# A change to a kernel

A Trainium2 kernel in raw Bass. Each change is traced through the code before it is run; then its result is given, and at the end why.

## The inputs

From the reference program:

~~~python
D_MODEL = 1024
BATCH = 1
SEQ = 256
DEPTH = 1
CHUNK = 64
RET_HEADS = 4
RET_DK = 128
RET_DV = 256
RET_QK_WIDTH = RET_HEADS * RET_DK
RET_V_WIDTH = RET_HEADS * RET_DV
LRU_WIDTH = 1024
LRU_BLOCKS = 4
LRU_BLOCK = LRU_WIDTH // LRU_BLOCKS
LRU_CONV = 4
LRU_C = 8.0
LRU_MIN_RAD = 0.9
LRU_MAX_RAD = 0.999
D_FF = 3 * D_MODEL
FFN_CONV = 3
ROPE_BASE = 10000.0
RMS_EPS = 1e-6
GN_EPS = 1e-6
IN_SIZES = (RET_QK_WIDTH, RET_QK_WIDTH, RET_V_WIDTH, RET_V_WIDTH,
            LRU_WIDTH, LRU_WIDTH, D_MODEL, D_MODEL)
D_IN = sum(IN_SIZES)
SPLIT_POINTS = tuple(sum(IN_SIZES[:i + 1]) for i in range(len(IN_SIZES) - 1))
DEPTH_2 = 2
D_MIX = D_MODEL
GLA_HEADS = 4
GLA_DV = 64
GLA_DK = GLA_DV // 2
GLA_GATE_RANK = 16
GLA_TAU = 16.0
GLA_CHUNK = 64
CONV_CH = D_MIX // 4
CONV_WIDTH = 31
SWA_Q_HEADS = 8
SWA_KV_HEADS = 2
SWA_HEAD_DIM = 64
SWA_WINDOW = 128
SWA_BLOCK = 128
D_FF_2 = 2816
LN_EPS = 1e-5
_drawn_inputs = setup_inputs
def setup_inputs(seed=0):
    out = dict(first_inputs(seed))
    for name, value in second_inputs(seed + 1).items():
        if name != "x":
            out[name + "_2"] = value
    return out
def setup_inputs(seed=0):
    import zlib
    import numpy as np
    out = dict(_drawn_inputs(seed))
    spreads = {}
    factors = {'merge_gate_b': 8.0,
     'ret_gn_w': 4.042,
     'lru_b_r': 52.164,
     'lru_b_i': 29.375,
     'ffn_conv_b': 2.881,
     'conv_ln_b_2': 3.617,
     'lru_conv_b': 3.187,
     'norm2_w': 2.786}
    for name, (base, spread) in spreads.items():
        noise = np.random.default_rng([zlib.crc32(name.encode()), seed]).standard_normal(out[name].shape)
        drawn = base * np.exp(spread * noise) if base else spread * noise
        out[name] = __import__('jax').numpy.asarray(drawn.astype(out[name].dtype))
    for name, factor in factors.items():
        out[name] = (out[name] * factor).astype(out[name].dtype)
    return out
~~~

## The kernel

This version passes the check below. Parts that the changes do not touch are left out, as marked.

~~~python
from contextlib import ExitStack
import numpy as np
import concourse.bass as bass
from concourse import mybir
F32 = mybir.dt.float32
F32R = mybir.dt.float32r
I32 = mybir.dt.int32
U8 = mybir.dt.uint8
ACT = mybir.ActivationFunctionType
ALU = mybir.AluOpType
AX = mybir.AxisListType.X
P = 128
T = 256
TT = T // P
D = 1024
KT = D // P
UC = 256
FT = UC // P
NS = 3
# ... lines 20 to 23 left out
SWH, SWD = 8, 64
GH, GDK, GDV = 4, 32, 64
TAPS = 31
RING = 4
LEV = 8
RMS_EPS = 1e-6
# ... lines 30 to 40 left out
U1_END = U1_DOWN + 12
# ... lines 42 to 60 left out
ST_RVAR, ST_1 = range(2)
# ... lines 62 to 65 left out
HELD = 3
SHARED = (20, 10)
SUM_TAPS = [(f, tap) for f in range(2) for tap in range(SHARED[f])]
SUM_AT = [n - f - 1 for n, (f, tap) in enumerate(SUM_TAPS)]
# ... lines 70 to 76 stand in the diff
    both, last = units[:-HELD], units[-HELD:]
    return [(c, t) for c in both for t in range(TT)] + [(c, t) for t in range(TT) for c in last]
def head_passes(units):
    first, both = units[:HELD], units[HELD:]
    return [(c, t) for t in range(TT) for c in first] + [(c, t) for c in both for t in range(TT)]
def pass_counts():
# ... lines 83 to 85 left out
    order += tail_passes(range(U1_DOWN, U1_END))
    for l in range(LAYERS):
        c = U1_END + UL * l
# ... lines 89 to 95 left out
(N_LRU, N_IN, N_UP1, N_F, N_L) = (-2, -1, 0, 1, 2)
# ... lines 97 to 123 left out
        after = (a[:, None] > mid[None, :]) & (a[:, None] <= a[None, :])
        before = (a[:, None] > a[None, :]) & (a[:, None] <= mid[None, :])
# ... lines 126 to 139 left out
    names, at, parts = {}, 0, []
# ... lines 141 to 149 left out
def after(eng, s, n, e=0):
# ... lines 151 to 154 left out
def build(nc, io, out):
    with ExitStack() as ctx:
        def sb(name, shape, dt=F32, scope=ctx):
            return scope.enter_context(nc.sbuf_tensor(name, shape, dt))
        def sem(name):
            return ctx.enter_context(nc.semaphore(name))
        x_t = sb("x_t", [P, TT, D])
# ... lines 162 to 177 left out
        raw = [sb(f"raw{s}", [P, KT, UC]) for s in range(NS)]
        w_hi = [sb(f"w_hi{s}", [P, KT, UC], F32R) for s in range(NS)]
        w_lo = [sb(f"w_lo{s}", [P, KT, UC], F32R) for s in range(NS)]
# ... lines 181 to 187 left out
        var8, rstd8 = sb("var8", [P, 8]), sb("rstd8", [P, 8])
# ... lines 189 to 236 left out
        up = sb("up", [P, 2, T + TAPS - 1], scope=m2)
# ... lines 238 to 250 left out
        ks, v_t = sq2[:, 0, :], sq2[:, 1, :]
        stream = [ctx.enter_context(nc.psum_tensor(f"stream{n}", [P, 512], F32)) for n in range(3)]
        psm = ctx.enter_context(nc.psum_tensor("psm", [P, 4, 512], F32))
        ps7 = ctx.enter_context(nc.psum_tensor("ps7", [P, 512], F32))
        raw_loaded = [sem(f"raw_loaded{s}") for s in range(NS)]
        w_hi_ready, w_split, w_half_split, unit_used = (sem(n) for n in (
            "w_hi_ready", "w_split", "w_half_split", "unit_used"))
        rg_done, group_evac = sem("rg_done"), sem("group_evac")
        psm_full, psm_free, ps7_full, ps7_free, stat_full = (sem(n) for n in (
# ... lines 260 to 269 left out
        var8_ready, rstd8_ready = sem("var8_ready"), sem("rstd8_ready")
# ... lines 271 to 314 left out
        def _(sp):
            def fill(c, halves):
                s = c % NS
                if c >= NS:
                    sp.wait_ge(w_split, c - NS + 1)
                    if c - NS in POOL_UNITS:
                        sp.wait_ge(w_half_split, POOL_UNITS.index(c - NS) + 1)
                elif c:
                    sp.wait_ge(raw_loaded[c - 1], 32)
                for dst, src in halves(raw[s]):
                    sp.dma_start(dst, src).then_inc(raw_loaded[s], 16)
# ... lines 326 to 340 left out
            sp.dma_start(x_t[:, :, :], io["x"][0].rearrange("(t p) d -> p t d", p=P)).then_inc(x_loaded, 16)
# ... lines 342 to 390 left out
            for l in range(LAYERS):
# ... lines 392 to 399 left out
                for n in range(2):
                    col = 1296 + P * n
# ... lines 402 to 410 left out
            for t in range(TT):
                for h in range(2):
                    sp.wait_ge(x_ready, x_count(NORMS - 1, t, h))
                    sp.dma_start(out[0, t * P:t * P + P, 512 * h:512 * h + 512], halve(x_t, t, h)).then_inc(out_stored, 16)
            sp.wait_ge(out_stored, 4 * 16)
        @block.gpsimd
        def _(pool):
# ... lines 418 to 427 left out
            def half_lo(c):
                s = c % NS
                pool.wait_ge(w_hi_ready, c + 1)
                nc.gpsimd.tensor_tensor(w_lo[s][:, 4:KT, :], raw[s][:, 4:KT, :], w_hi[s][:, 4:KT, :].bitcast(F32),
                                        ALU.subtract).then_inc(w_half_split, 1)
# ... lines 433 to 440 stand in the diff
                nc.gpsimd.tensor_tensor(rstd8[:, 0:n], var8[:, 0:n], mhalf[:, 0:1].broadcast_to([P, n]),
                                        ALU.pow).then_inc(rstd8_ready, 1)
# ... lines 443 to 448 left out
            tile_roots(True, True, U1_END)
            for l in range(LAYERS):
# ... lines 451 to 454 left out
                nc.gpsimd.memset(up[:, :, 0:TAPS - 1], 0.0).then_inc(zeroed, 1)
# ... lines 456 to 479 left out
        def _(act):
# ... lines 481 to 493 left out
            def hi(c):
                if c >= TOTAL_UNITS:
                    return
                s = c % NS
                act.wait_ge(raw_loaded[s], loads(c))
                if c >= NS:
                    act.wait_ge(unit_used, USED[c - NS])
                n = 16 if c in GATE_UNITS else UC
                nc.scalar.activation(w_hi[s][:, :, 0:n], raw[s][:, :, 0:n], ACT.Copy).then_inc(w_hi_ready, 1)
# ... lines 503 to 507 left out
            def y_square(c, t, n, scale, ready=None):
                act.wait_ge(*(ready or (unit_used, DONE[c, t])))
                junk_free()
                count["y"] += 1
                nc.scalar.activation(junk[:, 0:512], y_bank(t, n), ACT.Square, scale=scale,
                                     accum_out=ms4[:, 2 * t + n:2 * t + n + 1]).then_inc(y_squared, 1)
            def x_half_square(added, t, n):
# ... lines 515 to 517 left out
                nc.scalar.activation(junk[:, 0:512], halve(x_t, t, n), ACT.Square, scale=1 / 32,
                                     accum_out=ms4[:, 2 * t + n:2 * t + n + 1]).then_inc(y_squared, 1)
            def x_square(i, t, scale):
                act.wait_ge(x_ready, x_count(i, t, 1))
                junk_free()
# ... lines 523 to 531 stand in the diff
                                                   scale=vecs[:, group, col + k:col + k + 1])
                    ins.then_inc(a_hi_ready, 1)
            def operand_hi(dst, src, ready, used=0):
                act.wait_ge(*ready)
                if used:
                    act.wait_ge(unit_used, USED[used - 1])
                nc.scalar.activation(dst, src, ACT.Copy).then_inc(op_hi_ready, 1)
# ... lines 539 to 543 left out
            for t in range(TT):
                nc.scalar.activation(x_scrap[:, t, :], x_t[:, t, :], ACT.Square,
# ... lines 546 to 565 left out
            nc.scalar.activation(sin2[:, :], ang[:, 0, :], ACT.Sin, scale=const("sgn")).then_inc(trig_ready, 1)
            act.wait_ge(ang_ready, 2)
            nc.scalar.activation(cos2[:, :], ang[:, 1, :], ACT.Sin).then_inc(trig_ready, 1)
            for u in range(4, 12):
                hi(u + 2)
                if u == 8:
                    act.wait_ge(lam_arg, 1)
                    nc.scalar.activation(sp_t[:, 1, :], sp_t[:, 0, :], ACT.Exp, scale=-1.0).then_inc(lam_exp, 1)
            act.wait_ge(group_evac, 12)
            act.wait_ge(rot_done, 1)
            for k in range(KT):
                nc.scalar.activation(xc[:, k, :], xl[:, k, 3:3 + T], ACT.Identity,
                                     bias=vecs[:, 0, V1["lconv_b"] + k:V1["lconv_b"] + k + 1],
                                     scale=vecs[:, 0, V1["lconv_w"] + 24 + k:V1["lconv_w"] + 25 + k]).then_inc(lru_conv0, 1)
# ... lines 580 to 584 left out
            for n in range(4):
# ... lines 586 to 588 left out
                nc.scalar.activation(g_ret[:, 2 * n:2 * n + 2, :], pair2(stream[u % 3][:, :]), ACT.Tanh,
                                     scale=0.5).then_inc(act_gate, 1)
# ... lines 591 to 593 left out
            for n in range(8):
# ... lines 595 to 601 left out
                dst = la if n < 4 else i_gate
                for f in range(2):
                    k = 2 * (n % 4) + f
                    col = 8 * (n // 4) + k
                    nc.scalar.activation(dst[:, k, :], stream[g % 3][:, f * T:f * T + T], ACT.Tanh,
                                         bias=half_b[:, col:col + 1], scale=0.5).then_inc(act_gate, 1)
# ... lines 608 to 610 left out
            for n in range(8):
# ... lines 612 to 616 left out
                dst = ga if n < 4 else gb
                for f in range(2):
                    k = 2 * (n % 4) + f
                    col = 16 + 8 * (n // 4) + k
                    nc.scalar.activation(dst[:, k, :], stream[g % 3][:, f * T:f * T + T], ACT.Tanh,
                                         bias=half_b[:, col:col + 1], scale=0.5).then_inc(act_gate, 1)
                if n == 0:
                    act.wait_ge(ge_cube, 1)
                    nc.scalar.activation(gel[:, :, :], gel[:, :, :], ACT.Tanh, scale=SQ2PI * GELU_C).then_inc(ge_th, 1)
# ... lines 626 to 652 left out
            def gelu_tanh(j):
                act.wait_ge(cube_ready, j + 1)
                nc.scalar.activation(th[:, j % 3, :], cub[:, j % 3, :], ACT.Tanh, scale=SQ2PI * GELU_C).then_inc(th_ready, 1)
            for j in range(NF1):
                act.wait_ge(unit_used, USED[U1_UP + j])
                nc.scalar.activation(cg[:, j % 3, :], stream[(G1_UP + j) % 3][:, 0:T], ACT.Identity,
                                     bias=vecs[:, 1, V1B["fconv_b"] + j:V1B["fconv_b"] + j + 1],
                                     scale=vecs[:, 1, V1B["fconv_w"] + 2 * NF1 + j:V1B["fconv_w"] + 2 * NF1 + j + 1]
# ... lines 661 to 672 left out
            x_half_square(5, 0, 0)
            x_half_square(6, 1, 0)
            for d in range(6, 9):
# ... lines 676 to 685 stand in the diff
            def ffn(c0, f):
                def pair_hi(g):
                    act.wait_ge(ht_full, NG * f + g + 1)
                    nc.scalar.activation(h_hi[:, 2 * g:2 * g + 2, :], pair2(h_bank(g)), ACT.Copy).then_inc(h_hi_ready, 1)
                for j in range(NF2):
                    g = j // 2
                    if j % 2:
                        for t in range(TT):
                            act.wait_ge(unit_used, DONE[c0 + j, t])
                            act.wait_ge(rstd_ready, root_count(norm_of(f), False, t))
                            nc.scalar.activation(th_t[:, 2 * (g % 2) + t, :], up_bank(g, t)[:, 0:UC], ACT.Tanh,
                                                 scale=rs4[:, 2 + t:3 + t]).then_inc(th_ready, 1)
# ... lines 698 to 705 left out
                for t in range(TT):
                    y_square(c0 + NF2 + 5, t, 0, 1 / 16)
                for d in range(6, 9):
                    hi(c0 + NF2 + d + 3)
# ... lines 710 to 733 stand in the diff
                psm0, ps70, op0 = PSM_1 + PSM_L * l, PS7_1 + PS7_L * l, 7 + 2 * l
                ffn(c0, 2 * l)
                cm, gm = c0 + UL_MIX, g0
                between(N_L + 3 * l, cm - 1, 1 / 16, 2 + l, 16, 1 / 32)
# ... lines 738 to 751 left out
                def tap_products(first, to):
                    act.wait_ge(up_ready, l + 1)
                    for n in range(first, to):
                        f, tap = SUM_TAPS[n]
                        at = VL["conv_w"] + 2 * tap + f
                        if tap and SUM_AT[n] >= RING_N:
                            act.wait_ge(pool_tap, N_SUMS * l + SUM_AT[n] - RING_N + 1)
                        nc.scalar.activation(tap_ring[:, SUM_AT[n] % RING_N, :] if tap else tap_sum[f], up[:, f, tap:tap + T],
                                             ACT.Copy, scale=vecs[:, 2 + l, at:at + 1]).then_inc(tap_product, 1)
                act.wait_ge(unit_used, USED[cm])
                act.wait_ge(rstd_ready, root_count(N_L + 3 * l, False, 1))
                for t in range(TT):
                    ins = nc.scalar.activation(vg[:, t, :], stream[gm % 3][:, t * T:t * T + T], ACT.Identity,
                                               scale=rs4[:, 2 + t:3 + t])
# ... lines 766 to 769 left out
                link(nc.scalar.activation(lg[:, 0, :], ps7[:, 0:T], ACT.Abs))
                link(nc.scalar.activation(lg[:, 0, :], lg[:, 0, :], ACT.Exp, scale=-1.0))
# ... lines 772 to 774 left out
                for t in range(TT):
                    for m in range(2):
                        ins = nc.scalar.activation(ek[:, 0, t, 4 * m:4 * m + 4, :],
                                                   psm[:, 2 * t + m, :].rearrange("p (n i) -> p n i", n=4), ACT.Exp)
                    ins.then_inc(e_ready, 1)
                hi(cm + 6)
                act.wait_ge(group_evac, gm + 5)
                nc.scalar.activation(th2[:, :, :], th2[:, :, :], ACT.Tanh, scale=0.5).then_inc(glu_th, 1)
# ... lines 783 to 791 stand in the diff
                tap_products(14, 22)
                exponentials(0)
                tap_products(22, len(SUM_TAPS))
# ... lines 795 to 797 left out
                nc.scalar.activation(sq2[:, :, :], pair2(psm[:, 3, :]), ACT.Square).then_inc(og_sq, 1)
                nc.scalar.activation(og[:, :, :], pair2(psm[:, 3, :]), ACT.Copy).then_inc(gla_free, 1)
                turned_probabilities(0, [psm[:, m, :] for m in range(3)])
                act.wait_ge(group_evac, gm + 9)
                nc.scalar.activation(th2[:, :, :], gr[:, :, :], ACT.Tanh, scale=0.5).then_inc(gr_th, 1)
# ... lines 803 to 811 left out
                act.wait_ge(silu_in, l + 1)
                nc.scalar.activation(th2[:, :, :], yc[:, :, :], ACT.Tanh).then_inc(silu_th, 1)
                operand_hi(b_hi[:, 2:4, :], hn[:, 2:4, :], op(op0 + 2))
# ... lines 815 to 823 stand in the diff
                x_square(i, 0, 1 / 16)
                turned_hi(i, 1, 2 + l, 32)
                x_square(i, 1, 1 / 16)
                ffn(c0 + UL_UP_B, 2 * l + 1)
                if l < LAYERS - 1:
                    between(N_L + 3 * l + 2, c0 + UL - 1, 1 / 16, 3 + l, 0, 1 / 16)
                else:
                    between(N_L + 3 * l + 2, c0 + UL - 1, 1 / 16)
        @block.vector
        def _(dve):
# ... lines 834 to 839 left out
                return chain["n"]
            def link(ins):
                after(dve, dve_chain, mark(ins), chain["e"])
# ... lines 843 to 854 stand in the diff
                V.tensor_tensor(dst, src, hi_part.bitcast(F32), ALU.subtract).then_inc(op_split, 1)
            def inv_rms(p7):
                dve.wait_ge(ps7_full, p7 + 1)
                V.tensor_copy(rb[:, :], ps7[:, T:2 * T]).then_inc(ps7_free, 1)
                dve.wait_ge(ps7_free, p7 + 1)
            def normalise(group, col):
                def lo_tile(k):
                    dve.wait_ge(a_hi_ready, k + 1)
                    V.tensor_tensor(a_lo[:, k, :], hn[:, k, :], a_hi[:, k, :].bitcast(F32),
                                    ALU.subtract).then_inc(a_split, 1)
                for k in range(KT):
                    V.scalar_tensor_tensor(out=hn[:, k, :], in0=psm[:, k // 2, k % 2 * T:k % 2 * T + T],
                                           scalar=vecs[:, group, col + k:col + k + 1],
                                           in1=rb[:, :], op0=ALU.mult, op1=ALU.mult).then_inc(normed, 1)
                    if k >= 2:
# ... lines 870 to 878 stand in the diff
                        V.scalar_tensor_tensor(out=a_lo[:, k, tok], in0=bank[:, n * P:n * P + P],
                                               scalar=vecs[:, group, col + k:col + k + 1],
                                               in1=a_hi[:, k, tok].bitcast(F32), op0=ALU.mult,
                                               op1=ALU.subtract).then_inc(a_split, 1)
            def two_halves(at, t, squared, eps):
                dve.wait_ge(y_squared, squared)
                V.scalar_tensor_tensor(out=var4[:, at + t:at + t + 1], in0=ms4[:, 2 * t:2 * t + 1], scalar=eps,
                                       in1=ms4[:, 2 * t + 1:2 * t + 2], op0=ALU.add, op1=ALU.add).then_inc(var_ready, 1)
            def next_variance(i, t, eps):
                dve.wait_ge(x_squared, 2 * (i - 1) + t + 1)
                V.tensor_scalar(var4[:, 2 + t:3 + t], mp2[:, t:t + 1], eps, None, ALU.add).then_inc(var_ready, 1)
            def add_half(c, t, n):
                dve.wait_ge(unit_used, DONE[c, t])
                V.tensor_tensor(halve(x_t, t, n), halve(x_t, t, n), y_bank(t, n), ALU.add).then_inc(x_added, 1)
            def gained(t, n, squared):
                dve.wait_ge(y_squared, squared)
                return mark(V.tensor_tensor(halve(y_gain, t, n), y_bank(t, n), gain[:, 512 * n:512 * n + 512], ALU.mult))
            def residual(i, t, gained_at):
                dve.wait_ge(rstd_ready, root_count(i, True, t))
                for h in range(2):
                    dve.wait_ge(dve_chain, gained_at[h])
                    V.scalar_tensor_tensor(out=halve(x_t, t, h), in0=halve(y_gain, t, h), scalar=rs4[:, t:t + 1],
                                           in1=halve(x_t, t, h), op0=ALU.mult, op1=ALU.add).then_inc(x_ready, 1)
# ... lines 902 to 929 left out
            V.tensor_scalar(var2[:, :], ms2[:, :], 1 / D, RMS_EPS, ALU.mult, ALU.add).then_inc(var_ready, 1)
# ... lines 931 to 950 left out
            for n in range(4):
# ... lines 952 to 972 left out
                if n == 3:
# ... lines 974 to 976 left out
                    V.tensor_copy(sinks[:, :, :], ps7[:, 0:LAYERS * 16].rearrange("p (l n) -> p l n", l=LAYERS)).then_inc(ps7_free, 1)
# ... lines 978 to 1001 left out
            for n in range(4):
# ... lines 1003 to 1011 left out
                if n < 3:
                    tap = 2 - n
                    for k in range(KT):
# ... lines 1015 to 1018 left out
                        col = V1["lconv_w"] + 8 * tap + k
                        ins = V.scalar_tensor_tensor(out=xc[:, k, :], in0=xl[:, k, tap:tap + T],
                                                     scalar=vecs[:, 0, col:col + 1], in1=xc[:, k, :],
# ... lines 1022 to 1028 left out
                return tile[:, 4 * b:4 * b + 4, :].rearrange("p (h d) n -> p h d n", h=2)
            def over_halves(b):
                return psm[:, b, :].rearrange("p (h o n) -> p h o n", h=2, o=1).broadcast_to([P, 2, 2, T])
# ... lines 1032 to 1043 stand in the diff
                        ins = V.tensor_tensor(heads(o_ret, b), heads(o_ret, b), over_halves(b), ALU.mult)
                    ins.then_inc(psm_free, 1)
            for n in range(8):
# ... lines 1047 to 1066 left out
            for n in range(8):
                lo(U1_GATES + n + 2)
                dve.wait_ge(act_gate, 20 + 2 * n + 2)
                dst = (ga if n < 4 else gb)[:, 2 * (n % 4):2 * (n % 4) + 2, :]
                V.tensor_scalar(dst, dst, 0.5, 0.5, ALU.mult, ALU.add).then_inc(group_evac, 1)
# ... lines 1072 to 1089 left out
            for n in range(4):
# ... lines 1091 to 1099 left out
                dst = ga[:, 2 * n:2 * n + 2, :]
                V.tensor_tensor(dst, dst, pair2(stream[g % 3][:, :]), ALU.mult).then_inc(group_evac, 1)
            for n in range(4):
# ... lines 1103 to 1105 left out
                dst, acc = gb[:, 2 * n:2 * n + 2, :], ga[:, 2 * n:2 * n + 2, :]
                V.tensor_tensor(dst, dst, pair2(stream[g % 3][:, :]), ALU.mult).then_inc(group_evac, 1)
                dve.wait_ge(group_evac, g + 1)
                V.tensor_tensor(acc, acc, dst, ALU.add).then_inc(op_ready, 1)
# ... lines 1110 to 1115 left out
            def scaled(t):
                dve.wait_ge(rstd_ready, root_count(N_UP1, False, t))
                for h in range(2):
                    V.tensor_scalar(halve(y_gain, t, h), halve(x_t, t, h), rs4[:, 2 + t:3 + t], None, ALU.mult).then_inc(x_ready, 1)
# ... lines 1120 to 1132 left out
            def hidden_lo(j):
                dve.wait_ge(h_hi_ready, j + 1)
                V.tensor_tensor(h_lo[:, j, :], hb[:, j % 3, :], h_hi[:, j, :].bitcast(F32), ALU.subtract).then_inc(h_split, 1)
# ... lines 1136 to 1142 left out
            for j in range(NF1):
                def col(tap):
# ... lines 1145 to 1163 left out
            def final_norm(t):
                dve.wait_ge(rstd_ready, root_count(N_F, True, t))
                for h in range(2):
                    V.scalar_tensor_tensor(out=halve(x_t, t, h), in0=halve(x_t, t, h), scalar=rs4[:, t:t + 1],
# ... lines 1168 to 1177 left out
                lo(U1_DOWN + d + 3)
            add_half(U1_END - 1, 0, 1)
            two_halves(0, 0, 7, RMS_EPS)
# ... lines 1181 to 1192 stand in the diff
            def ffn(c0, f, i):
                def gate(g, t):
                    at = 2 * (g % 2) + t
                    dve.wait_ge(th_ready, NF1 + NF2 * f + 2 * g + t + 1)
                    link(V.scalar_tensor_tensor(out=ab[:, t, :], in0=th_t[:, at, :], scalar=1.0, in1=up_bank(g, t)[:, 0:UC],
                                                op0=ALU.add, op1=ALU.mult))
                    V.scalar_tensor_tensor(out=hb[:, at, :], in0=ab[:, t, :], scalar=r_sq[:, t:t + 1],
                                           in1=up_bank(g, t)[:, UC:2 * UC], op0=ALU.mult, op1=ALU.mult).then_inc(pair_gated, 1)
                def pair_lo(g):
                    dve.wait_ge(h_hi_ready, NF1 + NG * f + g + 1)
                    V.tensor_tensor(h_lo[:, 2 * g:2 * g + 2, :], pair2(h_bank(g)), h_hi[:, 2 * g:2 * g + 2, :].bitcast(F32),
                                    ALU.subtract).then_inc(h_split, 1)
# ... lines 1205 to 1220 left out
                at = [[gained(t, 0, y_squares(i) + t + 1)] for t in range(TT)]
# ... lines 1222 to 1224 left out
            def y_squares(i):
                return 8 + 4 * (i - N_L)
            def between(i, last, at, group=None, col=None, next_eps=None):
                squared = y_squares(i)
# ... lines 1229 to 1252 stand in the diff
                psm0, ps70, st0 = PSM_1 + PSM_L * l, PS7_1 + PS7_L * l, ST_1 + ST_L * l
                group = 2 + l
                def vec(name, k):
                    return vecs[:, group, VL[name] + k:VL[name] + k + 1]
                cm, gm = c0 + UL_MIX, g0
                at = ffn(c0, 2 * l, N_L + 3 * l)
                between(N_L + 3 * l, cm - 1, at, group, 16, RMS_EPS)
                def bank(n):
                    return stream[(gm + n) % 3]
                def conv(first, to):
                    dve.wait_ge(up_ready, l + 1)
                    for n in range(first, to):
                        tap = SHARED[0] + n
                        acc = (yc[:, 0, :], yc_sum[:, :])[n % 2]
                        x, w = up[:, 0, tap:tap + T], vec("conv_w", 2 * tap)
# ... lines 1268 to 1326 left out
                V.scalar_tensor_tensor(out=lg[:, 1, :], in0=ps7[:, 0:T], scalar=0.0, in1=lg[:, 0, :],
                                       op0=ALU.min, op1=ALU.subtract).then_inc(ps7_free, 1)
# ... lines 1329 to 1369 left out
                dve.wait_ge(stat_full, st0 + ST_GLA + 1)
                V.tensor_scalar(var8[:, :], psm[:, 3, 0:8], RMS_EPS, None, ALU.add).then_inc(var8_ready, 1)
# ... lines 1372 to 1401 left out
                V.tensor_tensor(yc[:, :, :], yc[:, :, :], over2(cbank[:, T:2 * T]), ALU.subtract).then_inc(centred, 1)
                lo(cm + 11)
                dve.wait_ge(stat_full, st0 + ST_CVAR + 1)
# ... lines 1405 to 1407 left out
                    ins = V.scalar_tensor_tensor(out=yc[:, f, :], in0=yc[:, f, :], scalar=vec("ln_g", f),
                                                 in1=cbank[:, T:2 * T], op0=ALU.mult, op1=ALU.mult)
                link(ins)
# ... lines 1411 to 1433 stand in the diff
                turned_lo(i, 1, group, 32)
                next_variance(i, 1, 4 * RMS_EPS)
                at = ffn(c0 + UL_UP_B, 2 * l + 1, N_L + 3 * l + 2)
                if l < LAYERS - 1:
                    between(N_L + 3 * l + 2, c0 + UL - 1, at, group + 1, 0, 4 * RMS_EPS)
                else:
                    between(N_L + 3 * l + 2, c0 + UL - 1, at)
        @block.tensor
        def _(pe):
            passed = {"n": 0}
            a_hi, a_lo = a_tiles(N_IN)
            def mm(dst, lhs, rhs, start, stop):
                return nc.tensor.matmul(dst, lhs, rhs, start=start, stop=stop, skip_group_check=True)
            def split_unit(c):
                pe.wait_ge(w_split, c + 1)
# ... lines 1449 to 1452 left out
            def feature_major(s, dst, tiles, hi_t, lo_t, first, last, kts=range(KT), ready=None):
                for n, (lhs, at) in enumerate(tiles):
                    for k in kts:
# ... lines 1456 to 1458 left out
                        begin, end = first and n == 0 and k == kts[0], last and n == len(tiles) - 1 and k == kts[-1]
                        mm(to, lhs(w_hi[s], k), hi_t[:, k, :], begin, False)
                        mm(to, lhs(w_hi[s], k), lo_t[:, k, :], False, False)
                        ins = mm(to, lhs(w_lo[s], k), hi_t[:, k, :], False, end)
# ... lines 1463 to 1466 left out
            def token_major(s, dst, col, width, at, begin, a_hi, a_lo, tiles=range(TT), ready=None):
                for t in tiles:
                    to = dst[:, at + t * width:at + t * width + width]
                    tok = slice(t * P, t * P + P)
                    for k in range(KT):
                        w = slice(col, col + width)
                        if ready:
                            ready(k)
                        mm(to, a_hi[:, k, tok], w_hi[s][:, k, w], begin and t == 0 and k == 0, False)
# ... lines 1476 to 1482 stand in the diff
                for n, k in enumerate(ks):
                    if n == 2 and c in POOL_UNITS:
                        pe.wait_ge(w_half_split, POOL_UNITS.index(c) + 1)
                    if ready:
                        ready(k)
                    begin, end = first and n == 0, last and n == len(ks) - 1
# ... lines 1489 to 1494 stand in the diff
                tok = slice(t * P, t * P + P)
                h, l = deep(w_hi[c % NS]), deep(w_lo[c % NS])
                for n in range(2):
                    cols = slice(512 * n, 512 * n + 512)
                    for j, k in enumerate(ks):
                        if (n, t) == (0, 0):
                            ready(k)
                        mm(y_bank(t, n), hi_t[:, k, tok], h[:, j, cols], first and j == 0, False)
                        mm(y_bank(t, n), hi_t[:, k, tok], l[:, j, cols], False, False)
                        ins = mm(y_bank(t, n), lo_t[:, k, tok], h[:, j, cols], False, last and j == 1)
                        if n + j == 2:
                            end_pass(ins, c, t)
                        elif last and (n, j) == (0, 1):
                            ins.then_inc(half_done, 1)
                        if between[2 * n + j]:
                            between[2 * n + j]()
            def spin(bank, n):
                for _ in range(n):
                    mm(bank[:, 0:P], ident, ident, True, True)
            def turn(i, t, src):
                for bank, ks in xt_parts(t):
                    pe.wait_ge(x_ready, x_count(i, t, ks[0] // 4))
                    for n, k in enumerate(ks):
                        ins = nc.tensor.transpose(bank[:, n * P:n * P + P], src[:, t, k * P:k * P + P], ident)
                    ins.then_inc(xt_full, 1)
# ... lines 1520 to 1522 left out
            def a_ready(i, t):
                return lambda k: pe.wait_ge(a_split, KT + 2 * KT * i + KT * t + k + 1)
# ... lines 1525 to 1551 left out
            for u in range(8):
# ... lines 1553 to 1558 left out
                if u == 4:
# ... lines 1560 to 1562 left out
                    mm(ps7[:, 0:LAYERS * 16], ones_row[:, :], sink_row[:, :], True, True).then_inc(ps7_full, 1)
            def head_variance():
# ... lines 1565 to 1570 left out
                ins.then_inc(stat_full, 1)
# ... lines 1572 to 1631 left out
            def down(c0, nf, split, f, next_turn):
                for c, t in tail_passes(range(c0, c0 + 12)):
                    n, kg = (c - c0) // 6, DOWN_KG[(c - c0) // 6][(c - c0) % 6]
                    first, last = (c - c0) % 6 == 0, (c - c0) % 6 == 5
                    if (c, t) == (c0 + 11, 1) and next_turn:
                        next_turn()
                    ks = range(4 * kg, min(4 * kg + 4, nf))
                    if (n, t) == (0, 0):
                        pe.wait_ge(h_split, split(ks[-1]))
                    wide_pass(c, t, y_bank(t, n), h_hi, h_lo, ks, first, last)
                    if (c, t) == (c0, 1) and f is not None:
# ... lines 1643 to 1649 left out
                        ins = nc.tensor.transpose(h_bank(g)[:, n * T + t * P:n * T + t * P + P],
                                                  hb[:, 2 * (g % 2) + t, n * P:n * P + P], ident)
                ins.then_inc(ht_full, 1)
# ... lines 1653 to 1671 stand in the diff
                down(c0 + NF2, NF2, lambda k: NF1 + NG * f + k // 2 + 1, f, next_turn)
            for l in range(LAYERS):
                c0, g0 = U1_END + UL * l, G1_END + GL * l
                psm0, ps70 = PSM_1 + PSM_L * l, PS7_1 + PS7_L * l
                i = N_L + 3 * l
                ffn(c0, 2 * l, i, lambda: turn(i, 0, x_t))
# ... lines 1678 to 1704 left out
                def window_scores(b):
# ... lines 1706 to 1708 left out
                    for n in range(4):
                        half, j = n % 2, 2 * b + n // 2
                        part = slice(SWD * half, SWD * half + SWD)
# ... lines 1712 to 1740 left out
                def second_half(u):
                    end_pass(feature_major((cm + u) % NS, bank(u), BOTH[1:2], a_hi, a_lo, False, True), cm + u)
# ... lines 1743 to 1764 left out
                for t in range(TT):
                    g_t = cols(lg[:, 1, :], t)
                    mm(psm[:, 2 * t, :], g_t, lev[:, 0:4 * P], True, True)
                    mm(psm[:, 2 * t + 1, 0:3 * P], g_t, lev[:, 4 * P:7 * P], True, False)
                    ins = mm(psm[:, 2 * t + 1, 3 * P:4 * P], g_t, cols(lev, 7 + t), False, True)
                ins.then_inc(lev_ready, 1)
                second_half(3)
                unit(4)
                first_half(4)
                second_half(4)
                unit(5)
                first_half(5, range(2))
                gla_scores(0)
                first_half(5, range(2, KT))
                second_half(5)
# ... lines 1780 to 1791 stand in the diff
                    ins = mm(psm[:, h, 0:P], head(ek[:, 1, 0, LEV - 1, :], h), head(qe[:, 1, LEV - 1, :], h), True, True)
                ins.then_inc(psm_full, 1)
                unit(7)
# ... lines 1795 to 1797 left out
                second_half(7)
# ... lines 1799 to 1802 left out
                second_half(8)
                psm_ready(PSM_L)
                gla_out = psm[:, 3, :]
                for t in range(TT):
                    for h in range(GH):
                        part, at, v = value(h)
                        mm(gla_out[part, at + t * P:at + t * P + P], vg[0:64, t, v], s_gla[0:64, t, h, :], h < 2 and t == 0, False)
                for h in range(GH):
                    part, at, v = value(h)
# ... lines 1812 to 1815 left out
                for t in range(TT):
                    for h in range(GH):
                        part, at, v = value(h)
# ... lines 1819 to 1828 left out
                ins.then_inc(stat_full, 1)
                probabilities(0, [psm[:, m, :] for m in range(3)])
                def window_out():
                    for h in range(SWH):
                        f, part = h // 2, slice(SWD * (h % 2), SWD * (h % 2) + SWD)
# ... lines 1834 to 1848 left out
                for f in range(2):
                    for t in range(TT):
                        for h in range(2):
                            at, part = 4 * t + 2 * f + h, slice(GDV * h, GDV * h + GDV)
# ... lines 1853 to 1864 left out
                def conv_variance():
# ... lines 1866 to 1869 left out
                    ins.then_inc(stat_full, 1)
# ... lines 1871 to 1925 left out
~~~

## The check

Each version is built for the chip and then run in the instruction-level simulator with its race detector on. The run must end, and the outputs must be finite and agree with the reference within bounds. A version can fail by a data race, a semaphore race, a deadlock, NaN or inf, wrong values, a read of memory that it has not written, or a refusal by the build. The simulator fills memory that was never written with NaN and refuses most reads of bytes that still belong to an earlier tile.

## Change 1, to the kernel above

~~~diff
--- before.py
+++ after.py
@@ -70,7 +70,7 @@
 N_SUMS, RING_N = len(SUM_TAPS) - sum(n > 0 for n in SHARED), 6
 DVE_N, PE_N = TAPS - SHARED[0], TAPS - SHARED[1]
 FF_UNITS = [U1_END] + [U1_END + UL * l + n for l in range(LAYERS) for n in (UL_UP_B, UL)][:-1]
-POOL_UNITS = [c + n for c in FF_UNITS for n in (1, 2)]
+POOL_UNITS = [c + 1 for c in FF_UNITS]
 GATE_UNITS = [U1_END + UL * l + UL_MIX + 1 for l in range(LAYERS)]
 TAP_SLOT = (0, 1, 2, 3, 16, 17, 18, 19, *range(4, 16), *range(20, 31))
 def tail_passes(units):
@@ -433,8 +433,8 @@
             def tile_roots(post, pre, up=None):
                 for at in [0, 1] * post + [2, 3] * pre:
                     inverse_root(rs4[:, at:at + 1], var4[:, at:at + 1], 1)
-                    if up is not None and at < 2:
-                        half_lo(up + 1 + at)
+                    if up is not None and at == 0:
+                        half_lo(up + 1)
             def power_heads(n):
                 done["head"] += 1
                 pool.wait_ge(var8_ready, done["head"])
@@ -523,9 +523,11 @@
                 count["x"] += 1
                 nc.scalar.activation(junk[:, :], x_t[:, t, :], ACT.Square, scale=scale,
                                      accum_out=mp2[:, t:t + 1]).then_inc(x_squared, 1)
-            def turned_hi(i, t, group, col):
+            def turned_hi(i, t, group, col, part=None):
                 a_hi, _ = a_tiles(i)
                 for q, (bank, ks) in enumerate(xt_parts(t)):
+                    if part not in (None, q):
+                        continue
                     act.wait_ge(xt_full, xt_count(i, t, q))
                     for n, k in enumerate(ks):
                         ins = nc.scalar.activation(a_hi[:, k, t * P:t * P + P], bank[:, n * P:n * P + P], ACT.Identity,
@@ -676,10 +678,11 @@
                 hi(U1_DOWN + d + 3)
             x_half_square(7, 0, 1)
             hi(U1_END)
+            turned_hi(N_F, 0, 2, 0, 0)
             hi(U1_END + 1)
-            turned_hi(N_F, 0, 2, 0)
+            turned_hi(N_F, 0, 2, 0, 1)
+            hi(U1_END + 2)
             x_half_square(8, 1, 1)
-            hi(U1_END + 2)
             x_square(N_F, 0, 1 / 16)
             turned_hi(N_F, 1, 2, 0)
             x_square(N_F, 1, 1 / 16)
@@ -710,24 +713,28 @@
             def norm_of(f):
                 return 1 + 3 * (f // 2) + 2 * (f % 2)
             def between(i, last, scale, group=None, col=None, next_scale=None):
-                to_mixer = group is not None and col
                 y_square(last, 0, 1, scale)
-                hi(last + 1)
-                if not to_mixer:
+                if group is None:
+                    y_square(last, 1, 1, scale)
+                elif col:
+                    hi(last + 1)
+                    turned_hi(i, 0, group, col)
                     hi(last + 2)
-                if group is not None:
-                    turned_hi(i, 0, group, col)
-                if to_mixer:
+                    y_square(last, 1, 1, scale)
+                    hi(last + 3)
+                    turned_hi(i, 1, group, col)
+                    x_square(i, 0, next_scale)
+                    x_square(i, 1, next_scale)
+                else:
+                    turned_hi(i, 0, group, col, 0)
+                    hi(last + 1)
+                    turned_hi(i, 0, group, col, 1)
                     hi(last + 2)
-                y_square(last, 1, 1, scale)
-                if not to_mixer:
+                    y_square(last, 1, 1, scale)
                     hi(last + 3)
-                if group is not None:
                     x_square(i, 0, next_scale)
                     turned_hi(i, 1, group, col)
                     x_square(i, 1, next_scale)
-                if to_mixer:
-                    hi(last + 3)
             b_hi, b_lo = b_tiles(B_MIX)
             for l in range(LAYERS):
                 c0, g0 = U1_END + UL * l, G1_END + GL * l
@@ -783,9 +790,10 @@
                 hi(cm + 7)
                 tap_products(0, 8)
                 hi(cm + 8)
-                tap_products(8, 14)
+                tap_products(8, 12)
                 act.wait_ge(ps7_full, ps70 + PS7_V + 1)
                 nc.scalar.activation(vs[:, :, :], ps7[:, 0:T].rearrange("p (t n) -> p t n", t=TT), ACT.Copy).then_inc(ps7_free, 1)
+                tap_products(12, 14)
                 act.wait_ge(psm_full, psm0 + PSM_CROSS + 1)
                 nc.scalar.activation(s_cross[:, :, :], psm[:, :, 0:P], ACT.Copy).then_inc(psm_free, 1)
                 hi(cm + 9)
@@ -815,9 +823,10 @@
                 i, last = N_L + 3 * l + 1, cm + 12
                 y_square(last, 0, 0, 1 / 32, (half_done, TT * l + 1))
                 y_square(last, 0, 1, 1 / 32)
+                turned_hi(i, 0, 2 + l, 32, 0)
                 hi(last + 1)
+                turned_hi(i, 0, 2 + l, 32, 1)
                 hi(last + 2)
-                turned_hi(i, 0, 2 + l, 32)
                 y_square(last, 1, 0, 1 / 32, (half_done, TT * l + 2))
                 y_square(last, 1, 1, 1 / 32)
                 hi(last + 3)
@@ -843,12 +852,17 @@
             def lo(c):
                 if c >= TOTAL_UNITS:
                     return
-                s = c % NS
                 dve.wait_ge(w_hi_ready, c + 1)
                 n = 16 if c in GATE_UNITS else UC
-                ks = slice(0, 4 if c in POOL_UNITS else KT)
-                V.tensor_tensor(w_lo[s][:, ks, 0:n], raw[s][:, ks, 0:n], w_hi[s][:, ks, 0:n].bitcast(F32),
-                                ALU.subtract).then_inc(w_split, 1)
+                part(c, slice(0, 4 if c in POOL_UNITS else KT), n).then_inc(w_split, 1)
+            def part(c, ks, n=UC):
+                s = c % NS
+                return V.tensor_tensor(w_lo[s][:, ks, 0:n], raw[s][:, ks, 0:n], w_hi[s][:, ks, 0:n].bitcast(F32), ALU.subtract)
+            def lo_around(c, work):
+                dve.wait_ge(w_hi_ready, c + 1)
+                part(c, slice(0, 4))
+                work()
+                part(c, slice(4, KT)).then_inc(w_split, 1)
             def operand_lo(dst, src, hi_part):
                 count["op_lo"] += 1
                 dve.wait_ge(op_hi_ready, count["op_lo"])
@@ -870,9 +884,11 @@
                         lo_tile(k - 2)
                 lo_tile(KT - 2)
                 lo_tile(KT - 1)
-            def turned_lo(i, t, group, col):
+            def turned_lo(i, t, group, col, part=None):
                 a_hi, a_lo = a_tiles(i)
                 for q, (bank, ks) in enumerate(xt_parts(t)):
+                    if part not in (None, q):
+                        continue
                     dve.wait_ge(a_hi_ready, KT + xt_count(i, t, q))
                     for n, k in enumerate(ks):
                         tok = slice(t * P, t * P + P)
@@ -1032,12 +1048,12 @@
             for n in range(4):
                 u = 16 + n
                 lo(u + 2)
+                if n == 2:
+                    dve.wait_ge(stat_full, ST_RVAR + 1)
+                    V.tensor_scalar(var8[:, :], ps7[:, 0:8], RMS_EPS, None, ALU.add).then_inc(var8_ready, 1)
                 dve.wait_ge(act_gate, n + 1)
                 V.scalar_tensor_tensor(out=g_ret[:, 2 * n:2 * n + 2, :], in0=g_ret[:, 2 * n:2 * n + 2, :], scalar=1.0,
                                        in1=pair2(stream[u % 3][:, :]), op0=ALU.add, op1=ALU.mult).then_inc(group_evac, 1)
-                if n == 2:
-                    dve.wait_ge(stat_full, ST_RVAR + 1)
-                    V.tensor_scalar(var8[:, :], ps7[:, 0:8], RMS_EPS, None, ALU.add).then_inc(var8_ready, 1)
                 if n == 3:
                     dve.wait_ge(psm_full, PSM_VAR + 1)
                     for b in range(2):
@@ -1181,12 +1197,12 @@
             dve.wait_ge(gain_loaded, 16)
             final_norm(0)
             lo(U1_END)
+            turned_lo(N_F, 0, 2, 0, 0)
             lo(U1_END + 1)
-            turned_lo(N_F, 0, 2, 0)
+            turned_lo(N_F, 0, 2, 0, 1)
             add_half(U1_END - 1, 1, 1)
-            two_halves(0, 1, 8, RMS_EPS)
+            lo_around(U1_END + 2, lambda: two_halves(0, 1, 8, RMS_EPS))
             final_norm(1)
-            lo(U1_END + 2)
             next_variance(N_F, 0, 4 * RMS_EPS)
             turned_lo(N_F, 1, 2, 0)
             next_variance(N_F, 1, 4 * RMS_EPS)
@@ -1229,24 +1245,32 @@
                 two_halves(0, 0, squared + 3, 4 * RMS_EPS)
                 at[0].append(gained(0, 1, squared + 3))
                 residual(i, 0, at[0])
-                to_mixer = group is not None and col
-                lo(last + 1)
-                if not to_mixer:
+                def second():
+                    two_halves(0, 1, squared + 4, 4 * RMS_EPS)
+                    at[1].append(gained(1, 1, squared + 4))
+                if group is None:
+                    second()
+                    residual(i, 1, at[1])
+                elif col:
+                    lo(last + 1)
+                    turned_lo(i, 0, group, col)
+                    second()
+                    residual(i, 1, at[1])
+                    turned_lo(i, 1, group, col)
+                    next_variance(i, 0, next_eps)
+                    next_variance(i, 1, next_eps)
                     lo(last + 2)
-                if group is not None:
-                    turned_lo(i, 0, group, col)
-                two_halves(0, 1, squared + 4, 4 * RMS_EPS)
-                at[1].append(gained(1, 1, squared + 4))
-                residual(i, 1, at[1])
-                if not to_mixer:
                     lo(last + 3)
-                if group is not None:
+                else:
+                    turned_lo(i, 0, group, col, 0)
+                    lo(last + 1)
+                    turned_lo(i, 0, group, col, 1)
+                    lo_around(last + 2, second)
+                    residual(i, 1, at[1])
+                    lo(last + 3)
                     next_variance(i, 0, next_eps)
                     turned_lo(i, 1, group, col)
                     next_variance(i, 1, next_eps)
-                if to_mixer:
-                    lo(last + 2)
-                    lo(last + 3)
             b_hi, b_lo = b_tiles(B_MIX)
             for l in range(LAYERS):
                 c0, g0 = U1_END + UL * l, G1_END + GL * l
@@ -1411,23 +1435,27 @@
                 for f in range(2):
                     ins = V.tensor_scalar(yc[:, f, :], yc[:, f, :], vec("ln_b", f), 0.5, ALU.add, ALU.mult)
                 ins.then_inc(silu_in, 1)
-                lo(cm + 12)
+                dve.wait_ge(w_hi_ready, cm + 13)
+                part(cm + 12, slice(0, 4))
                 dve.wait_ge(silu_th, l + 1)
                 V.scalar_tensor_tensor(out=hn[:, 2:4, :], in0=th2[:, :, :], scalar=1.0, in1=yc[:, :, :],
                                        op0=ALU.add, op1=ALU.mult).then_inc(op_ready, 1)
                 operand_lo(b_lo[:, 2:4, :], hn[:, 2:4, :], b_hi[:, 2:4, :])
+                part(cm + 12, slice(4, KT)).then_inc(w_split, 1)
                 i, last, squared = N_L + 3 * l + 1, cm + 12, y_squares(N_L + 3 * l + 1)
                 dve.wait_ge(gain_loaded, 16 * i)
                 at = [[gained(0, 0, squared + 1)]]
                 two_halves(0, 0, squared + 2, RMS_EPS)
                 at[0].append(gained(0, 1, squared + 2))
                 residual(i, 0, at[0])
+                turned_lo(i, 0, group, 32, 0)
                 lo(last + 1)
-                lo(last + 2)
-                turned_lo(i, 0, group, 32)
+                turned_lo(i, 0, group, 32, 1)
                 at.append([gained(1, 0, squared + 3)])
-                two_halves(0, 1, squared + 4, RMS_EPS)
-                at[1].append(gained(1, 1, squared + 4))
+                def second():
+                    two_halves(0, 1, squared + 4, RMS_EPS)
+                    at[1].append(gained(1, 1, squared + 4))
+                lo_around(last + 2, second)
                 residual(i, 1, at[1])
                 lo(last + 3)
                 next_variance(i, 0, 4 * RMS_EPS)
@@ -1476,7 +1504,7 @@
                         mm(to, a_lo[:, k, tok], w_hi[s][:, k, w], False, False)
                         ins = mm(to, a_hi[:, k, tok], w_lo[s][:, k, w], False, t == TT - 1 and k == KT - 1)
                 return ins
-            def wide_pass(c, t, dst, hi_t, lo_t, ks, first, last, ready=None):
+            def wide_pass(c, t, dst, hi_t, lo_t, ks, first, last, ready=None, between=None):
                 split_unit(c)
                 tok = slice(t * P, t * P + P)
                 h, l = wide(w_hi[c % NS]), wide(w_lo[c % NS])
@@ -1489,6 +1517,8 @@
                     mm(dst, hi_t[:, k, tok], h[:, n, :], begin, False)
                     mm(dst, hi_t[:, k, tok], l[:, n, :], False, False)
                     ins = mm(dst, lo_t[:, k, tok], h[:, n, :], False, end)
+                    if between and n == 1:
+                        between()
                 end_pass(ins, c, t)
             def deep_pass(c, t, hi_t, lo_t, ks, first, last, ready, between):
                 split_unit(c)
@@ -1653,19 +1683,19 @@
             down(U1_DOWN, NF1, lambda k: k + 1, None, lambda: turn(N_F, 0, x_t))
             def ffn(c0, f, i, next_turn):
                 a_hi, a_lo = a_tiles(i - 1)
+                def second_tile():
+                    if i == N_L:
+                        spin(psm[:, 0, :], 1)
+                    turn(i - 1, 1, x_t)
+                    if i == N_L:
+                        spin(ps7, 1)
                 for c, t in head_passes(range(c0, c0 + NF2)):
                     j = c - c0
                     g, m = j // 2, j % 2
                     if g > 1 and m == 0:
                         pe.wait_ge(pair_gated, NF2 * f + 2 * (g - 2) + t + 1)
                     wide_pass(c, t, up_bank(g, t)[:, :], a_hi, a_lo, range(4 * m, 4 * m + 4), m == 0, m == 1,
-                              a_ready(i - 1, t) if j < 2 else None)
-                    if (j, t) == (1, 0):
-                        if i == N_L:
-                            spin(psm[:, 0, :], 1)
-                        turn(i - 1, 1, x_t)
-                        if i == N_L:
-                            spin(ps7, 1)
+                              a_ready(i - 1, t) if j < 2 else None, second_tile if (j, t) == (2, 0) else None)
                     if (m, t) == (0, 1) and g and g % 2 == 0:
                         turn_hidden(f, g - 2)
                         turn_hidden(f, g - 1)
@@ -1780,12 +1810,12 @@
                 unit(6)
                 first_half(6)
                 gla_scores(1)
-                second_half(6)
                 pe.wait_ge(group_evac, gm + 6)
                 pe.wait_ge(ps7_free, ps70 + PS7_V)
                 for t in range(TT):
                     ins = nc.tensor.transpose(cols(ps7, t), cols(v_t, t), ident)
                 ins.then_inc(ps7_full, 1)
+                second_half(6)
                 conv_taps(2)
                 psm_ready(PSM_CROSS)
                 for h in range(GH):
~~~

### Trace

1. The hunks in diff order:
   - `POOL_UNITS` shrinks to one unit per feed-forward start. Pool's `tile_roots` does one `half_lo(up + 1)` (`w_lo`, `w_half_split`).
   - ACT: `turned_hi` gains `part`. The `hi` calls, squares and turns are reordered at N_F, in `between` and at the mixer's end. `vs` (ps7) is copied earlier among the tap products.
   - DVE: `lo` is split into `part`, and `lo_around` is new (`raw`, `w_hi`, `w_lo`, one `w_split`). `turned_lo` gains `part`. The ret head variance moves earlier (ps7, `stat_full`). The N_F, `between` and mixer-end sequences are reordered.
   - PE: `wide_pass` gains a callback, and the turn of tile 1 moves inside pass (2, 0). The v transpose moves ahead of `second_half(6)`.

2. Pool units. `POOL_UNITS = [c + 1 for c in FF_UNITS]`. `FF_UNITS` holds U1_END and, per layer, c0+UL_UP_B and c0+UL without the last. Pool calls `half_lo(up + 1)`, which waits `w_hi_ready >= c+1` and writes `w_lo[s][:, 4:KT, :]`. PE waits `w_half_split >= index+1` at n == 2 of a unit in the list, and SP does so before refilling raw. With one unit per list entry these counts match one `half_lo` per `up`. The later `tile_roots` calls are left out, but these waits require one increment for each listed unit.

3. ACT and DVE order at N_F. `hi(U1_END+2)` waits `USED[U1_END-1]`, which comes with pass (U1_END-1, 1). Before that pass PE issues `turn(N_F, 0)`, which needs `final_norm(0)`, and that is ahead on DVE. `x_half_square(8, 1, 1)` follows and needs `add_half(U1_END-1, 1, 1)`, which DVE issues before `lo_around`. The inner `two_halves(0, 1, 8, ...)` then gets its `y_squared` 8. No cycle appears here.

4. `lo_around` on (U1_END+2). It waits `w_hi_ready >= U1_END+3`, subtracts rows 0:4 with no increment, runs the work, then subtracts rows 4:8 with `w_split` + 1. Does PE see the first half? Both writes are on VectorE, whose queue the Trainium skill gives as strict FIFO on its PSUM page, and the increment is on the later write. U1_END+2 is no longer a Pool unit, so all eight rows belong to DVE. Here the ownership agrees.

5. `lo_around(last + 2, second)` in `between`. The call for the next layer is `between(N_L + 3 * l + 2, c0 + UL - 1, at, group + 1, 0, ...)`, whose `col` is 0, so the else branch runs. Then last = c0+UL-1. The next feed-forward starts at last+1 = c0+UL, which is in `FF_UNITS` for l = 0, since the guard is `l < LAYERS - 1`. Its Pool unit is c0+UL+1 = last+2. That is exactly the unit given to `lo_around`, whereas at N_F (last = U1_END-1) the unit given was last+3.
   - DVE does `part(last+2, slice(0, 4))`, then `second()`, then `part(last+2, slice(4, KT))`. The last call writes `w_lo[s][:, 4:8, :]`. Unlike `lo`, `lo_around` has no test of `POOL_UNITS`.
   - Pool does `half_lo(last+2)`, the same slot s = (last+2) % 3, the same rows 4:8, all 256 columns.

6. Does anything order these two writes? Pool's comes after `inverse_root(rs4[:, 0:1], ...)`, and waits for `w_hi_ready >= last+3`. DVE waits for the same `w_hi_ready` value, then for `y_squared` in `second()`. Its earlier wait on `rstd_ready` in `residual(i, 0, at[0])` covers only Pool's root, which precedes `half_lo` on the Pool queue. The wait that could imply a later Pool point, `residual(i, 1, at[1])`, stands after the `lo_around`. Nothing shown on DVE waits for `w_half_split`. In the other direction, Pool's next root needs `var_ready` from `second()`, but `half_lo` precedes that root. So neither write is ordered before the other: a write-write overlap between GpSimd and VectorE. The skill's overview says engines run in parallel and synchronise only through semaphores. Equal values do not remove the unordered access.

7. The mixer end repeats the pattern. `last = cm + 12`, and the calls `lo(last + 1)`, `lo_around(last + 2, second)`, `lo(last + 3)` split the first three units of the next feed-forward. UL_UP_B is on a line left out; the printed sequence, with 13 mixer units cm..cm+12 followed by `ffn(c0 + UL_UP_B, ...)`, makes it UL_MIX+13. Its Pool unit is then cm+14 = last+2, and DVE writes the upper rows too. This occurs in layer 0, before the case of step 5.

8. PE's turn inside pass (2, 0). Does it deadlock? `turn(i-1, 1, x_t)` needs `residual(i, 1, ...)`. DVE reaches it after the split of last+2 and, at `between`, splits last+3 next, before `turned_lo(i, 1, ...)`. ACT issues `hi(last+3)` before `turned_hi(i, 1, ...)`. Pass (2, 0) waits only for `w_split` of c0+2, which does not need the turn. As for banks, the earlier code let pass (2, 0) write its bank straight after the turn with no wait for readers, so a shared bank would already have been a conflict; the transposes therefore clear bits of other banks.

9. The mixer branch of `between`: `lo(last+1)`, `turned_lo` 0, `second`, residual, `turned_lo` 1 match ACT's `hi(last+1)`, `turned_hi` 0, `hi(last+2)`, squares, `hi(last+3)`, `turned_hi` 1. That order closes. At `part(cm+12, ...)` unit cm+12 is not a Pool unit; DVE waits `w_hi_ready >= cm+13` and increments once.

10. The v transpose before `second_half(6)` still waits `group_evac >= gm+6` and `ps7_free`, with group 5 already issued by `second_half(5)`. ACT copies `vs` after twelve products, still behind `ps7_full`. The moved ret variance waits `stat_full`; its producer's place among the PE units is on lines left out.

11. No earlier stop is established by the printed lines. The overlap of steps 5 to 7 stands on every schedule, because no wait connects DVE's rows 4:8 with Pool's. Values would agree and the counts would still be met, so the forecast is that the race detector reports the two writes of `w_lo`, first at the mixer's end in layer 0.

Verdict before the run: it fails with a data race (chance of passing: 6 in 100).

### Result

The version failed with a data race.

~~~text
RaceCondition: Single-core race (core 0)
WRITE(w_lo0) without proper synchronization with prior op WRITE(w_lo0) which is Pool instruction #59, but this WRITE is only synchronized with Pool instructions through #58.
Prior Instruction I-959 :  PL TensorTensor wait:S[w_hi_ready]>=127 out=[dt.float32r@w_lo0_set+1024:[[2048, 128], [1, 1024]]] in=[dt.float32@raw0_set+1024:[[2048, 128], [1, 1024]], dt.float32@w_hi0_set+1024:[[2048, 128], [1, 1024]]] op=AluOpType.subtract  update:S[w_half_split]++1
Current Instruction I-4384 : DVE TensorTensor out=[dt.float32r@w_lo0_set+1024:[[2048, 128], [1, 1024]]] in=[dt.float32@raw0_set+1024:[[2048, 128], [1, 1024]], dt.float32@w_hi0_set+1024:[[2048, 128], [1, 1024]]] op=AluOpType.subtract  update:S[w_split]++1
~~~

## Trying a fix

Steps 5 to 7 found this. Pool I-959 is `half_lo` for unit 126 (`w_hi_ready` 127), slot 0; DVE I-4384 is the last `part` in `lo_around`. Both write `w_lo0` from +1024, rows 4:8. DVE is synchronised only through Pool #58, not #59.

~~~diff
--- before.py
+++ after.py
@@ -861,7 +861,8 @@
             def lo_around(c, work):
                 dve.wait_ge(w_hi_ready, c + 1)
-                part(c, slice(0, 4))
+                top = 4 if c in POOL_UNITS else KT
+                part(c, slice(0, top // 2))
                 work()
-                part(c, slice(4, KT)).then_inc(w_split, 1)
+                part(c, slice(top // 2, top)).then_inc(w_split, 1)
             def operand_lo(dst, src, hi_part):
                 count["op_lo"] += 1
~~~

For a Pool unit, DVE now writes rows 0:2 and 2:4, leaving 4:8 to `half_lo`; at N_F all eight rows stay on DVE. Both `last + 2` calls are mended. `w_split` and `w_half_split` counts are unchanged, and PE already waits for Pool's rows at n == 2. The remaining risk is a hidden fault in the turn and `spin` inside pass (2, 0), whose banks are on left-out lines, or in the moved ret variance. Chance of passing: 85 in 100.

The patched version passed the check.

The pass confirms that the double write was the fault, at least in the simulator; the patched version was not run on a chip. The patch cures it: `lo_around` leaves rows 4:8 of a Pool unit to `half_lo` and adds no wait. The work still sits between two subtractions, though of two rows each for a Pool unit. It mends both `last + 2` calls, which no run tested apart.

## Why change 1 failed

Two engines' writes to the same bytes need a synchronising wait between them; the rule is the message's. Before the change every VectorE split of a weight unit on the printed lines went through `lo`, which stops at row 4 for any unit in `POOL_UNITS`, so each row had one writer and no wait between the two engines was needed there.

On a chip, both engines subtract the same operands; PE waits `w_split` and `w_half_split` before rows 4:8, and SP waits both before refilling `raw`. By the code only the checker objects; equal rounding to float32r on both engines was not run.

The trace in hindsight. The forecast of a data race was right, and steps 5 and 6 decided it. Step 7 obtained the mixer site by inferring UL_UP_B, which is not printed; slot 0 and unit 126 do not contradict a mixer end in layer 0, as step 11 forecast, but without the left-out values they do not prove it. Step 8's bank argument leaned on the earlier code, and lines 1449 to 1452, which follow the printed wait of `split_unit`, are left out, so its "waits only for `w_split`" is not established. Step 8 also passed over the spins: their banks, `psm[:, 0, :]` and `ps7`, are printed, contrary to the wording of the try, and it is the banks behind `up_bank` and `xt_parts` that are on left-out lines. The patch does not touch the moved turn, the earlier v transpose or the moved ret variance, so the passing run settles those doubts for the simulator.

To carry over. When a helper that splits a tile between two engines is bypassed by a new one, check for each unit number passed to it that the new helper writes none of the rows that another engine writes, unless a chain of waits orders the two writes.
